# A change to a kernel

A Trainium2 kernel in raw Bass for eight cores. Each change is traced through the code before it is run; then its result is given, and at the end why.

## The inputs

From the reference program:

~~~python
D_MODEL = 1024
BATCH = 4
SEQ = 4096
DEPTH = 1
GRID_W = 64
HEAD_DIM = 64
D_ATTN = D_MODEL // 2
N_Q_HEADS = D_ATTN // HEAD_DIM
N_KV_HEADS = 2
Q_PER_KV = N_Q_HEADS // N_KV_HEADS
D_KV = N_KV_HEADS * HEAD_DIM
Q_BLOCK = 128
ROPE_THETA = 10000.0
AXIS_DIM = HEAD_DIM // 2
N_FREQ = AXIS_DIM // 2
D_LRU = D_MODEL // 2
LRU_BLOCKS = 8
LRU_BLOCK_W = D_LRU // LRU_BLOCKS
LRU_C = 8.0
CONV_W = 4
CONV_PAD = (2, 1)
N_DIR = 2
D_MIX = D_ATTN + D_LRU
D_IN = D_ATTN + 2 * D_KV + 2 * D_LRU
D_FF = 4 * D_MODEL
D_PLE = 256
NORM_EPS = 1e-6
def setup_inputs(seed: int = 0) -> dict:
    key = jax.random.key(seed)
    ks = jax.random.split(key, 24)
    f32 = jnp.float32
    nrm = lambda k, shape, s: jax.random.normal(k, shape, f32) * s
    gain = lambda k, shape: 1.0 + 0.02 * jax.random.normal(k, shape, f32)
    u = jax.random.uniform(ks[12], (DEPTH, N_DIR, D_LRU), f32, 0.9, 0.999)
    a0 = u ** (1.0 / LRU_C)
    lam = jnp.log(a0) - jnp.log1p(-a0)
    return {
        "x": nrm(ks[0], (BATCH, SEQ, D_MODEL), 1.0),
        "p": nrm(ks[1], (DEPTH, BATCH, SEQ, D_PLE), 1.0),
        "mix_norm": gain(ks[2], (DEPTH, D_MODEL)),
        "w_in": nrm(ks[3], (DEPTH, D_MODEL, D_IN), D_MODEL ** -0.5),
        "q_norm": gain(ks[4], (DEPTH, HEAD_DIM)),
        "k_norm": gain(ks[5], (DEPTH, HEAD_DIM)),
        "conv_w": nrm(ks[6], (DEPTH, CONV_W, D_LRU), CONV_W ** -0.5),
        "conv_b": nrm(ks[7], (DEPTH, D_LRU), 0.01),
        "lru_wa": nrm(ks[8], (DEPTH, N_DIR, LRU_BLOCKS, LRU_BLOCK_W, LRU_BLOCK_W), LRU_BLOCK_W ** -0.5),
        "lru_ba": nrm(ks[9], (DEPTH, N_DIR, D_LRU), 0.01),
        "lru_wx": nrm(ks[10], (DEPTH, N_DIR, LRU_BLOCKS, LRU_BLOCK_W, LRU_BLOCK_W), LRU_BLOCK_W ** -0.5),
        "lru_bx": nrm(ks[11], (DEPTH, N_DIR, D_LRU), 0.01),
        "lru_lambda": lam,
        "attn_out_norm": gain(ks[13], (DEPTH, D_ATTN)),
        "lru_out_norm": gain(ks[14], (DEPTH, D_LRU)),
        "w_out": nrm(ks[15], (DEPTH, D_MIX, D_MODEL), D_MIX ** -0.5),
        "mlp_norm": gain(ks[16], (DEPTH, D_MODEL)),
        "w_up": nrm(ks[17], (DEPTH, D_MODEL, D_FF), D_MODEL ** -0.5),
        "w_down": nrm(ks[18], (DEPTH, D_FF, D_MODEL), D_FF ** -0.5),
        "ple_norm": gain(ks[19], (DEPTH, D_MODEL)),
        "w_ple_gate": nrm(ks[20], (DEPTH, D_MODEL, D_MODEL), D_MODEL ** -0.5),
        "w_ple_proj": nrm(ks[21], (DEPTH, D_PLE, D_MODEL), D_PLE ** -0.5),
        "final_norm": gain(ks[22], (D_MODEL,)),
    }
~~~

## The kernel

This version passes the check below. Parts that the changes do not touch are left out, as marked.

~~~python
import numpy as np
import concourse.bass as bass
import concourse.mybir as mybir
from concourse.bass_utils import run_bass_kernel_spmd
F32 = mybir.dt.float32
BF16 = mybir.dt.bfloat16
ALU = mybir.AluOpType
AF = mybir.ActivationFunctionType
AX = mybir.AxisListType
D = 1024
S_FULL = 4096
TOK = 2048
D_IN = 1792
# ... lines 14 to 18 left out
P_MIX, P_MLP, P_PLE, P_CONV, P_CONVB, P_LBA, P_LBX, P_LAM, P_AG, P_LG, P_FG = 0, 8, 16, 24, 44, 48, 56, 64, 72, 76, 80
M_NB, M_TMP, M_THI, M_TLO, M_HBA, M_HBX, M_HCL = 16, 17, 24, 44, 64, 72, 80
class T:
# ... lines 22 to 28 left out
    def c(self, lo, hi, p0=0, np_=128):
        return self.v(lo, [[1, hi - lo]], p0, np_)
    def full(self):
        return self.c(0, self.ncols)
    def rev(self, off, n):
        return self.v(off + n - 1, [[-1, n]])
class Place:
    def __init__(self, nc, at, end):
        self.nc, self.at, self.end = nc, at, end
    def take(self, name, ncols, dt):
        t = T(self.nc, name, ncols, dt, self.at)
        self.at += (ncols * (4 if dt == F32 else 2) + 63) // 64 * 64
        assert self.at <= self.end, (name, self.at, self.end)
        return t
class Count:
    def __init__(self, sem):
        self.sem, self.n = sem, 0
    def on(self, inst):
        inst.then_inc(self.sem, 1)
# ... lines 48 to 125 stand in the diff
def last_use(w):
    k, i = divmod(w, 20)
    p = PIECES[i]
    return USE[(p[0], k) + p[1:]]
def build_program():
# ... lines 131 to 145 left out
    w_in_v = w_in.rearrange("(c p) n -> p c n", p=128)
    xT_v = xT_d.rearrange("(c p) n -> p c n", p=128)
    out_v = out_d.rearrange("(c p) n -> p c n", p=128)
    END = 229344
    K = Place(nc, 16512, END)
# ... lines 151 to 154 left out
    prm = K.take("prm", 96, F32)
# ... lines 156 to 162 left out
    GX = [K.take(f"GX{i}", TOK, BF16) for i in range(4)]
    PT = [K.take(f"PT{i}", 1024, BF16) for i in range(4)]
    dn = [K.take(f"dn{i}", 512, F32) for i in range(2)]
    y0_at = K.at
    y0 = [K.take(f"y0{i}", 512, F32) for i in range(4)]
    ysq_at = K.at
    ysq = [K.take(f"ysq{i}", 512, BF16) for i in range(4)]
    WP = K.take("WP", 2048, BF16)
    r0 = K.at
# ... lines 172 to 179 stand in the diff
    winf = A.take("winf", 8 * 1024, BF16)
    GCq = [A.take(f"GCq{i}", 256, F32) for i in range(2)]
    GSq = [A.take(f"GSq{i}", 256, F32) for i in range(2)]
    GCk = [A.take(f"GCk{i}", 256, F32) for i in range(2)]
    GSk = [A.take(f"GSk{i}", 256, F32) for i in range(2)]
# ... lines 185 to 200 left out
    wsf = [A4.take(f"wsf{c}", 1024, F32) for c in range(8)]
    C = Place(nc, c0, END)
# ... lines 203 to 215 stand in the diff
    rlt = [T(nc, f"rlt{i}", 512, F32, xcb_at + i * 2048) for i in range(2)]
    AT = T(nc, "AT", 32 * 512, BF16, r0)
# ... lines 218 to 231 left out
    def PS(bank, off, dims, p0=0, np_=128):
        st = psf.ap[0][0]
        return bass.AP(psf.tensor, psf.offset + p0 * st + bank * 512 + off, [[st, np_]] + [list(d) for d in dims])
    def PSB(bank, off, dims, p0=0, np_=128):
# ... lines 236 to 251 stand in the diff
    s_qk, s_exp, s_pv, s_ud, s_ua, s_y0, s_ysq = (sem("s_qk"), sem("s_exp"), sem("s_pv"), sem("s_ud"), sem("s_ua"),
                                                  sem("s_y0"), sem("s_ysq"))
    s_fp, s_fa, s_fd = sem("s_fp"), sem("s_fa"), sem("s_fd")
    s_dg, s_gelu, s_xcb, s_aa, s_a2, s_sqt, s_scan, s_yl, s_ylq, s_rl, s_yln = (
        sem("s_dg"), sem("s_gelu"), sem("s_xcb"), sem("s_aa"), sem("s_a2"), sem("s_sqt"), sem("s_scan"), sem("s_yl"),
        sem("s_ylq"), sem("s_rl"), sem("s_yln"))
    d_cv = [sem(f"d_cv{i}") for i in range(20)]
    d_ring, d_hx, d_pb, d_out = [sem(f"d_ring{i}") for i in range(N_RING)], sem("d_hx"), sem("d_pb"), sem("d_out")
# ... lines 260 to 263 left out
    def fm_before(blk):
        return 8 * blk if blk <= 4 else 32 + 4 * (blk - 4)
    with nc.Block() as block:
        @block.sync
        def _(e):
            def tabs(blk):
                sl, gl = blk % 2, blk * 512
                if blk >= 2:
                    e.wait_ge(s_tab, blk - 1)
                e.dma_start(out=tabC[sl].v(0, [[64, 4], [1, 64]]),
                            in_=ropeC[gl:gl + 512, :].rearrange("(t p) f -> p t f", p=128)).then_inc(d_tab[sl], 16)
                e.dma_start(out=tabS[sl].v(0, [[64, 4], [1, 64]]),
                            in_=ropeS[gl:gl + 512, :].rearrange("(t p) f -> p t f", p=128)).then_inc(d_tab[sl], 16)
            e.dma_start(out=prm.full(), in_=prm_d[:, :]).then_inc(d_prm, 16)
            e.dma_start(out=gq.full(), in_=gqk.partition_broadcast(128)).then_inc(d_prm, 16)
            for c in range(8):
# ... lines 280 to 286 stand in the diff
                if tb:
                    e.wait_ge(s_fd, EMPTIED[USE["out", tb - 1, 7]][1])
                e.dma_start(out=HX.v(0, [[512, 8], [1, 512]]),
                            in_=xT_v[:, :, tb * 512:(tb + 1) * 512]).then_inc(d_hx, 16)
            def stores(tb):
                for d in range(8):
# ... lines 293 to 299 stand in the diff
                if tb == 0:
                    e.wait_ge(d_cv[i], 16)
                if w >= N_RING:
                    e.wait_ge(s_fp, last_use(w - N_RING) + 1)
# ... lines 304 to 311 left out
        def _(e):
# ... lines 313 to 316 left out
            def square(out, in_):
                return e.tensor_tensor(out=out, in0=in_, in1=in_, op=ALU.mult)
# ... lines 319 to 322 left out
            e.wait_ge(q.sem, q.n)
            q.on(e.affine_select(out=identf.full(), in_=identf.full(), pattern=[[-1, 128]],
                                 compare_op=ALU.not_equal, fill=1.0, base=0, channel_multiplier=1))
            e.wait_ge(q.sem, q.n)
            e.tensor_copy(out=identb.full(), in_=identf.full()).then_inc(s_const, 1)
            for i in range(8):
                i_ = e.memset(VX[i].v(64, [[192, 4], [1, 64]]), 1.0)
# ... lines 330 to 365 stand in the diff
                    i_ = square(ylq[tb % 2].c(cc * 512, (cc + 1) * 512), YLF[cc].c(tb * 512, (tb + 1) * 512))
                i_.then_inc(s_ylq, 1)
            def y_sq(u):
                if u >= 4:
                    e.wait_ge(s_fp, USE["assq", u // 4 - 1] + 1)
                e.wait_ge(s_y0, u + 1)
                square(ysq[u % 4].full(), y0[u % 4].full()).then_inc(s_ysq, 1)
# ... lines 373 to 386 left out
            def down(tb, d, part):
                if part == 3:
                    if d == 0:
                        e.wait_ge(s_fp, USE["hssq", tb, 0] + 1)
                    e.wait_ge(s_h2, 8 * tb + d + 1)
                    h_sq(d)
            def proj(tb, d):
                if d == 0:
                    e.wait_ge(s_fp, USE["hssq", tb, 1] + 1)
# ... lines 396 to 405 stand in the diff
                if u[0] in todo:
                    todo[u[0]](*u[1:])
        @block.tensor
        def _(e):
# ... lines 410 to 416 stand in the diff
                    i_ = mm(PS(6, 0, [[1, 512]]), ones.full(), sqx.c(c * 512, (c + 1) * 512), c == 0, c == 7)
                i_.then_inc(s_ssq, 1)
            def cols(blk):
                e.wait_ge(s_l, blk + 1)
                for i in range(4):
                    i_ = mm(PS(6, i, [[1, 1]]), lb[blk % 2].c(i * 128, (i + 1) * 128, np_=1), onef.c(0, 1, np_=1), True, True)
                i_.then_inc(s_cpe, 1)
# ... lines 424 to 430 left out
                        e.transpose(out=PSB(7, g * 128, [[1, 128]]), in_=qr.c(g * 128, (g + 1) * 128), identity=identb.full())
                e.transpose(out=PSB(7, 512, [[1, 128]]), in_=qr.c(512, 640), identity=identb.full()).then_inc(s_qt, 1)
# ... lines 433 to 438 stand in the diff
                    i_ = mm(PS(4 + n % 2, 0, [[1, 512]]), winf.c(c * 1024 + j * 128, c * 1024 + (j + 1) * 128),
                            xT[blk % 3].c(c * 512, (c + 1) * 512), c == 0, c == 7)
                i_.then_inc(s_fm, 1)
            def qkv(t):
                blk, i = t // 4, t % 4
                x_, b0 = xT[blk % 3], (t % 2) * 2
                if i == 0:
                    e.wait_ge(d_xT[blk % 3], 16 * (blk // 3 + 1))
# ... lines 447 to 449 left out
                for c in range(8):
                    if t == 0:
                        e.wait_ge(s_winq, c + 1)
                    if own(blk):
                        mm(PS(b0, 0, [[1, 512]]), x_.c(c * 512 + i * 128, c * 512 + (i + 1) * 128),
                           winq.c(c * 768, c * 768 + 512), c == 0, c == 7)
                    i_ = mm(PS(b0 + own(blk), 0, [[1, 256]]), x_.c(c * 512 + i * 128, c * 512 + (i + 1) * 128),
                            winq.c(c * 768 + 512, c * 768 + 768), c == 0, c == 7)
# ... lines 458 to 468 stand in the diff
                    fm_group(blk, 2 * i, n + 2 * i)
# ... lines 470 to 477 stand in the diff
            def qk(n):
                qb, g, kt = n // 128, (n // 32) % 4, n % 32
                if n >= 2:
                    e.wait_ge(s_exp, n - 1)
                for h2 in range(2):
                    i_ = mm(PS(2 * (n % 2) + h2, 0, [[1, 512]]),
                            KT[kt // 4].c((kt % 4) * 128, (kt % 4 + 1) * 128, p0=64 * h2, np_=64),
                            QT[qb].c(g * 512, (g + 1) * 512, p0=64 * h2, np_=64), True, True)
                i_.then_inc(s_qk, 1)
            def pv(n):
                u, kt = n // 32, n % 32
                e.wait_ge(s_exp, n + 1)
                if kt == 0 and u >= 1:
                    e.wait_ge(s_ud, 2 * u)
                    e.wait_ge(s_ua, 2 * u)
                for h2 in range(2):
                    vo = (kt % 4) * 192 + 64 * h2
                    i_ = mm(PS(4 + h2, 0, [[1, 512]]), VX[kt // 4].c(vo, vo + 128),
# ... lines 496 to 519 stand in the diff
                e.wait_ge(s_ylq, tb + 1)
                for cc in range(4):
                    i_ = mm(FB(u), ones.full(), ylq[tb % 2].c(cc * 512, (cc + 1) * 512), cc == 0, cc == 3)
                i_.then_inc(s_fp, 1)
            def assq(tb):
# ... lines 525 to 547 left out
            def hssq(tb, k):
# ... lines 549 to 554 left out
            def up(tb, j):
# ... lines 556 to 564 left out
            def down(tb, d, part):
# ... lines 566 to 577 left out
            def pgate(tb, d):
# ... lines 579 to 587 left out
            def proj(tb, d):
# ... lines 589 to 595 left out
                i_.then_inc(s_fp, 1)
            todo = {"conv": conv, "gate": gate, "lssq": lssq, "assq": assq, "out": out, "hssq": hssq, "up": up,
                    "down": down, "pgate": pgate, "proj": proj}
            e.wait_ge(s_qke, 32)
            e.wait_ge(s_fme, 48)
            e.wait_ge(s_vx, 32)
# ... lines 602 to 620 stand in the diff
        def _(e):
            q = Count(q_act)
            def act(out, in_, func, **kw):
                return e.activation(out=out, in_=in_, func=func, **kw)
            loaded = []
            def table(*names):
                if not loaded or loaded[-1] not in names:
                    e.preload_act_table_set(TABLES[names[0]])
                    loaded.append(names[0])
# ... lines 630 to 635 left out
            def squares(blk, half):
                if half == 0:
                    e.wait_ge(d_xT[blk % 3], 16 * (blk // 3 + 1))
                    if blk:
                        e.wait_ge(s_ssq, blk)
                for c in range(4 * half, 4 * half + 4):
                    i_ = act(sqx.c(c * 512, (c + 1) * 512), xT[blk % 3].c(c * 512, (c + 1) * 512), AF.Square)
                if half:
                    i_.then_inc(s_sqx, 1)
            def logs(blk):
                e.wait_ge(s_ssq, blk + 1)
                if blk >= 2:
                    e.wait_ge(s_cpe, blk - 1)
                    e.wait_ge(s_fme, fm_before(blk - 1))
                act(lb[blk % 2].full(), PS(6, 0, [[1, 512]]), AF.Ln, scale=1.0 / D, bias=EPS).then_inc(s_l, 1)
                e.wait_ge(s_l, blk + 1)
                act(sb[blk % 2].full(), lb[blk % 2].full(), AF.Exp, scale=-0.5).then_inc(s_s, 1)
            def columns(blk):
                e.wait_ge(s_cpe, blk + 1)
                act(colS[blk % 2].full(), PS(6, 0, [[1, 4]]), AF.Exp, scale=-0.5)
                act(colE[blk % 2].full(), PS(6, 0, [[1, 4]]), AF.Exp, bias=float(np.log(EPS))).then_inc(s_col, 1)
            def part1(t):
# ... lines 658 to 660 left out
                so, lo = (0, 0) if o else (512, 8)
# ... lines 662 to 667 left out
                act(VX[blk].v(i * 192, [[128, 2], [1, 64]]), PS(b0, vo, [[64, 2], [1, 64]]), AF.Copy,
                    scale=colS[blk % 2].c(i, i + 1)).then_inc(s_vx, 1)
                e.wait_ge(s_ss, t + 1)
                q.on(act(sstb[k].c(10 + lo, 20), sstb[k].c(lo, 10), AF.Ln, scale=1.0 / 64, bias=colE[blk % 2].c(i, i + 1)))
                e.wait_ge(q.sem, q.n)
                act(sstb[k].c(20 + lo, 30), sstb[k].c(10 + lo, 20), AF.Exp, scale=-0.5).then_inc(s_srt, 1)
            def part2(t):
                blk, i = t // 4, t % 4
                e.wait_ge(s_qt, t + 1)
# ... lines 677 to 682 stand in the diff
                e.wait_ge(d_wsq[c], 16)
# ... lines 684 to 704 stand in the diff
                if n >= 4:
                    e.wait_ge(s_pv, n - 3)
                table("tanh", "ln")
                act(PT[n % 4].full(), PS(2 * (n % 2), 0, [[1, 1024]]), AF.Exp, scale=SCALE,
                    bias=misc.c(M_NB, M_NB + 1)).then_inc(s_exp, 1)
            def sums_out(u):
                e.wait_ge(s_pv, 32 * u + 32)
                if u >= 4:
                    e.wait_ge(s_yan, 4 * (u // 4))
                if u >= 2:
# ... lines 715 to 742 stand in the diff
                e.wait_ge(s_fp, USE[u] + 1)
                if tb >= 2:
                    e.wait_ge(s_yln, 4 * (tb - 1))
                act(rlt[tb % 2].full(), FB(u), AF.Ln, scale=1.0 / 512, bias=EPS).then_inc(s_fa, 1)
                e.wait_ge(s_fa, EMPTIED[USE[u]][1])
                act(rlt[tb % 2].full(), rlt[tb % 2].full(), AF.Exp, scale=-0.5).then_inc(s_rl, 1)
            def root(u, ri, scale, power):
                e.wait_ge(s_fp, USE[u] + 1)
# ... lines 751 to 753 left out
            def assq(tb):
# ... lines 755 to 760 left out
            def hssq(tb, k):
# ... lines 762 to 769 left out
            def up(tb, j):
# ... lines 771 to 775 left out
            def h_bf(gcol, d):
                act(hb.c(d * 512, (d + 1) * 512), H.c(d * 512, (d + 1) * 512), AF.Copy,
                    scale=prm.c(gcol + d, gcol + d + 1)).then_inc(s_hb, 1)
            def out_after(tb, d):
                if d == 0 and tb:
                    e.wait_ge(s_fp, USE["pgate", tb - 1, 7] + 1)
                e.wait_ge(s_fd, EMPTIED[USE["out", tb, d]][1])
                h_bf(P_MLP, d)
            def down_after(tb, d, part):
                if part == 3:
                    e.wait_ge(s_h2, 8 * tb + d + 1)
                    h_bf(P_PLE, d)
            def pgate_after(tb, d):
# ... lines 789 to 809 stand in the diff
            q = Count(q_dve)
            def tt(out, in0, in1, op):
                return e.tensor_tensor(out=out, in0=in0, in1=in1, op=op)
            def ts(out, in0, s1, op0):
                return e.tensor_scalar(out=out, in0=in0, scalar1=s1, scalar2=None, op0=op0)
            def stt(out, in0, scalar, in1, op0, op1):
                return e.scalar_tensor_tensor(out=out, in0=in0, scalar=scalar, in1=in1, op0=op0, op1=op1)
            def sync(inst):
                e.wait_ge(q.sem, q.on(inst))
# ... lines 819 to 831 left out
            def tabs(blk):
                sl = blk % 2
# ... lines 834 to 840 left out
            def part1(t):
                blk, i, k = t // 4, t % 4, t % 2
                o, sl = own(blk), blk % 2
# ... lines 844 to 865 left out
                n_ = q.on(tt(t2.v(512, [[64, 2], [32, 2], [1, 32]]), qn.v(576, [[-64, 2], [32, 2], [1, 32]]),
# ... lines 867 to 869 left out
                e.wait_ge(q.sem, n_)
                if o:
                    tt(qr.v(0, [[32, 2], [64, 8], [1, 32]]), sq_.v(0, [[256, 2], [32, 8], [1, 32]]),
                       t2.v(0, [[256, 2], [32, 8], [1, 32]]), ALU.add)
                tt(qr.v(512, [[32, 2], [64, 2], [1, 32]]), sq_.v(512, [[64, 2], [32, 2], [1, 32]]),
                   t2.v(512, [[64, 2], [32, 2], [1, 32]]), ALU.add).then_inc(s_qr, 1)
            def fm_out(blk, j, n):
# ... lines 877 to 891 stand in the diff
            tabs(0)
            for t in range(32):
# ... lines 894 to 896 left out
                part1(t)
                n = fm_before(blk)
                if own(blk):
                    fm_out(blk, 2 * i, n + 2 * i)
# ... lines 901 to 908 stand in the diff
                e.tensor_copy(out=y0[u % 4].c(0, 512, np_=64), in_=PS(4, 0, [[1, 512]], np_=64)).then_inc(s_ud, 1)
            def recip(u, k):
                if k == 0:
                    e.wait_ge(s_ua, 2 * u + 2)
                    e.wait_ge(s_ud, 2 * u + 2)
                q.on(e.reciprocal(out=dn[u % 2].c(k * 128, (k + 1) * 128), in_=dn[u % 2].c(k * 128, (k + 1) * 128)))
# ... lines 915 to 960 stand in the diff
            def assq(tb):
# ... lines 962 to 964 left out
                for g in range(4):
                    stt(yan[g].full(), y0[g].full(), prm.c(P_AG + g, P_AG + g + 1), rr[0].full(), ALU.mult,
                        ALU.mult).then_inc(s_yan, 1)
# ... lines 968 to 979 left out
            def down(tb, d, part):
# ... lines 981 to 992 left out
            def pgate(tb, d):
# ... lines 994 to 1001 left out
            def proj(tb, d):
# ... lines 1003 to 1008 left out
            def hssq(tb, k):
                if k == 2:
                    e.wait_ge(s_r, 4 * tb + 4)
                    e.wait_ge(s_h3, 8 * tb + 8)
                    for d in range(8):
                        stt(ot[d].full(), h(d), prm.c(P_FG + d, P_FG + d + 1), rr[1].full(), ALU.mult, ALU.mult).then_inc(s_o, 1)
            todo = {"conv": conv, "gmul": gmul, "scan": scan, "comb": comb, "lssq": lssq, "assq": assq, "out": out,
# ... lines 1016 to 1032 stand in the diff
                if before and before[0] in after:
                    after[before[0]](*before[1:])
                before = u
    return nc
def _rope_tables_local(t):
# ... lines 1038 to 1040 left out
    col = (pos % 64).astype(np.float32)
# ... lines 1042 to 1046 left out
    C = np.concatenate([cs.reshape(S_FULL, 32), cs.reshape(S_FULL, 32)], axis=1)
# ... lines 1048 to 1058 left out
def prep_inputs(inp):
# ... lines 1060 to 1076 left out
    cols = np.concatenate([qcols, kcols, np.arange(640, D_IN)])
# ... lines 1078 to 1105 left out
    for t in range(2):
# ... lines 1107 to 1112 left out
        prm = np.zeros((128, 96), np.float32)
# ... lines 1114 to 1116 left out
        for cc in range(4):
# ... lines 1118 to 1129 left out
        wbd = np.zeros((16, 128, 128), np.float32)
# ... lines 1131 to 1166 left out
~~~

## The check

Each version is built for the chip and then run in the instruction-level simulator with its race detector on. The run must end, and the outputs must be finite and agree with the reference within bounds. A version can fail by a data race, a semaphore race, a deadlock, NaN or inf, wrong values, a read of memory that it has not written, or a refusal by the build. The simulator fills memory that was never written with NaN and refuses most reads of bytes that still belong to an earlier tile.

## Change 1, to the kernel above

~~~diff
--- before.py
+++ after.py
@@ -48,78 +48,79 @@
         self.n += 1
         return self.n
 NIT = 512
-GATES = [(cc, e, sl) for cc in range(4) for e, sl in ((1, 0), (1, 1), (1, 0), (1, 1), (0, 1), (0, 0))]
-CONVS = [(0, 3, 0), (0, 2, 1)]
-for cc_ in range(4):
-    CONVS += [(cc_, 1, 0), (cc_, 0, 1)] + ([(cc_ + 1, 3, 0), (cc_ + 1, 2, 1)] if cc_ < 3 else [])
+def place_of(cc, p):
+    i = (7 - p) % 4
+    return i if cc % 2 == 0 else 3 - i
+CONVS = [(cc_, 7 - i_, place_of(cc_, 7 - i_)) for cc_ in range(4) for i_ in range(8)]
+GATES = [(cc_, 1, 7 - i_, place_of(cc_, 7 - i_)) if i_ < 8 else (cc_, 0, i_ - 8, place_of(cc_, i_ - 8))
+         for cc_ in range(4) for i_ in range(12)]
+CONV_OF = [g_ // 12 * 8 + (g_ % 12 if g_ % 12 < 8 else 15 - g_ % 12) for g_ in range(48)]
+N_SET = 9
+ROOTS = 6
+def reader_before(n):
+    first = min(g for g in range(48) if CONV_OF[g] == n)
+    return max([g for g in range(first) if GATES[g][3] == CONVS[n][2]] + [-1])
 def lru_units():
-    us = []
-    def conv(n):
-        us.extend(("conv", n, half) for half in range(2))
-    def gate(g):
-        us.extend(("gate", g, ty, half) for ty in range(2) for half in range(2))
-        us.append(("gmul", g))
-    def roots(g):
-        us.append(("sqrt", g))
-        us.extend([("scan", g), ("scan", g + 1)])
-    conv(0)
-    conv(1)
-    us.append(("gelu",))
-    for cc in range(4):
-        g = cc * 6
-        gate(g)
-        gate(g + 1)
-        conv(cc * 4 + 2)
-        conv(cc * 4 + 3)
-        roots(g)
-        gate(g + 2)
-        gate(g + 3)
-        roots(g + 2)
-        gate(g + 4)
-        gate(g + 5)
-        if cc < 3:
-            conv(cc * 4 + 4)
-            conv(cc * 4 + 5)
-        roots(g + 4)
-        us.append(("comb", cc))
+    us = [("conv", n) for n in range(3)]
+    convs, roots = 3, 0
+    for g in range(48):
+        us.append(("gate", g, 0))
+        if convs < 32 and CONV_OF[min(g + 3, 47)] == convs:
+            us.append(("conv", convs))
+            convs += 1
+        us += [("gate", g, 1), ("gmul", g)]
+        if g == 47 or (g % ROOTS == 0 and g):
+            us.append(("sqrt", roots, roots + ROOTS))
+            for k in range(roots, roots + ROOTS):
+                us.append(("scan", k))
+                if k % 12 >= 8:
+                    us.append(("comb", k // 12, k % 12 - 8))
+            roots += ROOTS
     us.extend(("lssq", tb) for tb in range(4))
     return us
 def tail_units(tb):
-    us = [("assq", tb)]
+    us = [("assq", tb), ("gap", 4.3)]
     us += [("out", tb, d) for d in range(8)]
-    us += [("hssq", tb, 0)]
-    us += [("up", tb, j) for j in range(32)]
+    us += [("gap", 1.5)]
+    us += [("up", tb, j) for j in range(4)] + [("hssq", tb, 0)] + [("up", tb, j) for j in range(4, 32)]
     us += [("down", tb, d, part) for d in range(8) for part in range(4)]
-    us += [("hssq", tb, 1), ("pgate", tb, 0)]
+    us += [("gap", 3.0), ("hssq", tb, 1), ("pgate", tb, 0)]
     for d in range(1, 8):
         us += [("pgate", tb, d), ("proj", tb, d - 1)]
-    us += [("proj", tb, 7), ("hssq", tb, 2)]
+    us += [("proj", tb, 7), ("gap", 2.5), ("hssq", tb, 2)]
     return us
-COST = {"conv": 1.5, "gate": 0.97, "gmul": 0.0, "sqrt": 4.8, "scan": 0.0, "comb": 0.5, "gelu": 2.0, "lssq": 2.0,
+COST = {"conv": 0.75, "gate": 0.9, "gmul": 0.0, "sqrt": 6.2, "scan": 0.0, "comb": 0.0, "lssq": 2.0,
         "assq": 0.86, "out": 1.72, "hssq": 1.72, "up": 1.72, "down": 1.72, "pgate": 1.72, "proj": 0.43}
 EMPTIES = {"conv": "d", "gate": "a", "lssq": "a", "assq": "a", "out": "d", "hssq": "a", "up": "a", "down": "d",
            "pgate": "d", "proj": "d"}
-WINDOWS = [(lru_units(), 0, 122)] + [(tail_units(tb), 128 * (tb + 1) + 6, min(128 * (tb + 2) + 6, NIT)) for tb in range(3)]
-SLOTS = [[] for _ in range(NIT)]
+PAIRS = NIT // 2
+THIRD = tail_units(2)
+CUT = THIRD.index(("down", 2, 6, 0))
+WINDOWS = [(lru_units(), 0, 61), (tail_units(0), 67, 131), (tail_units(1), 131, 195), (THIRD[:CUT], 195, 256)]
+SLOTS = [[] for _ in range(PAIRS)]
 for us_, lo_, hi_ in WINDOWS:
-    tot_, sum_ = sum(COST[u_[0]] for u_ in us_), 0.0
-    for u_ in us_:
-        SLOTS[min(hi_ - 1, lo_ + int((hi_ - lo_) * sum_ / tot_))].append(u_)
-        sum_ += COST[u_[0]]
-LAST = tail_units(3)
+    costs_ = [u_[1] if u_[0] == "gap" else COST[u_[0]] for u_ in us_]
+    tot_, sum_ = sum(costs_), 0.0
+    for u_, c_ in zip(us_, costs_):
+        if u_[0] != "gap":
+            SLOTS[min(hi_ - 1, lo_ + int((hi_ - lo_) * sum_ / tot_))].append(u_)
+        sum_ += c_
+LAST = [u_ for u_ in THIRD[CUT:] + tail_units(3) if u_[0] != "gap"]
 UNITS = [u_ for s_ in SLOTS for u_ in s_] + LAST
-USE, EMPTIED = {}, []
-for u_ in UNITS:
+USE, EMPTIED, BANK, USE_BEFORE = {}, [], [], []
+for i_, u_ in enumerate(UNITS):
     if u_[0] in EMPTIES:
         if u_[0] == "down" and u_[3]:
             USE[u_] = USE[u_[:3] + (0,)]
             continue
-        USE[u_] = len(EMPTIED)
+        USE[u_] = k_ = len(EMPTIED)
         e_ = EMPTIES[u_[0]]
         EMPTIED.append((e_, 1 + sum(1 for x_, _ in EMPTIED if x_ == e_)))
-GATE_POS = {u_[1]: i_ for i_, u_ in enumerate(UNITS) if u_[0] == "gmul"}
-CONV_POS = {u_[1]: i_ for i_, u_ in enumerate(UNITS) if u_[0] == "conv"}
-CONV_OF = [max(n_ for n_ in CONV_POS if CONVS[n_][2] == GATES[g_][2] and CONV_POS[n_] < GATE_POS[g_]) for g_ in range(24)]
+        if i_ < len(UNITS) - len(LAST):
+            BANK.append(6 + k_ % 2)
+        else:
+            BANK.append((6, 7, 0, 1, 2, 3)[k_ % 6])
+        USE_BEFORE.append(max([j_ for j_ in range(k_) if BANK[j_] == BANK[k_]] + [-1]))
 PIECES = [("out", 3), ("out", 7)] + [("up", 4 * s_ + 3) for s_ in range(8)] + [("down", d_, 3) for d_ in range(8)] + [
     ("pgate", 3), ("pgate", 7)]
 N_RING = 3
@@ -172,8 +173,9 @@
     A = Place(nc, r0, END)
     XR = [A.take(f"XR{i}", 4100, BF16) for i in range(4)]
     c0 = A.at
+    xT = [None, None, A.take("xT2", 8 * 512, BF16)]
+    A.at += 6144
     sqx = A.take("sqx", 8 * 512, BF16)
-    xT = [None, None, A.take("xT2", 8 * 512, BF16)]
     xT[0] = A.take("xT0", 8 * 512, BF16)
     xT[1] = A.take("xT1", 8 * 512, BF16)
     winq = A.take("winq", 8 * 768, BF16)
@@ -203,13 +205,13 @@
     dg = C.take("dg", 40 * 128, BF16)
     wbd = C.take("wbd", 16 * 128, BF16)
     xc_at = C.at
-    xc = [C.take(f"xc{i}", 1024, F32) for i in range(2)]
+    xc = [C.take(f"xc{i}", 512, F32) for i in range(4)]
     xcb_at = C.at
-    xcb = [C.take(f"xcb{i}", 1024, BF16) for i in range(2)]
-    LR = [C.take(f"lr{i}", 1024, F32) for i in range(4)]
-    LA = [C.take(f"la{i}", 1024, F32) for i in range(4)]
-    LI = [C.take(f"li{i}", 1024, F32) for i in range(4)]
-    HF = [C.take(f"HF{i}", 1024, F32) for i in range(2)]
+    xcb = [C.take(f"xcb{i}", 512, BF16) for i in range(4)]
+    LR = [C.take(f"lr{i}", 512, F32) for i in range(N_SET)]
+    LA = [C.take(f"la{i}", 512, F32) for i in range(N_SET)]
+    LI = [C.take(f"li{i}", 512, F32) for i in range(N_SET)]
+    HF = [C.take(f"HF{i}", 512, F32) for i in range(2)]
     HB = C.take("HB", 2048, F32)
     YLF = [T(nc, f"YLF{i}", TOK, F32, r0 + i * 8256) for i in range(4)]
     ylq = [T(nc, f"ylq{i}", 4 * 512, BF16, xc_at + i * 4096) for i in range(2)]
@@ -236,16 +238,17 @@
         st = psb.ap[0][0]
         return bass.AP(psb.tensor, psb.offset + p0 * st + bank * 1024 + off, [[st, np_]] + [list(d) for d in dims])
     def FB(u):
-        return PS(6 + USE[u] % 2, 0, [[1, 512]])
+        return PS(BANK[USE[u]], 0, [[1, 512]])
     def sem(name):
         return nc.alloc_semaphore(name)
     d_prm, d_wbd, d_wp = sem("d_prm"), sem("d_wbd"), sem("d_wp")
-    d_wsq, d_wsf = [sem(f"d_wsq{c}") for c in range(8)], [sem(f"d_wsf{c}") for c in range(8)]
+    d_wsq, d_wsf, d_wsg = ([sem(f"d_wsq{c}") for c in range(8)], [sem(f"d_wsf{c}") for c in range(8)],
+                           [sem(f"d_wsg{c}") for c in range(8)])
     d_xT, d_tab = [sem(f"d_xT{i}") for i in range(3)], [sem(f"d_tab{i}") for i in range(2)]
     s_const, s_pads, s_lam, s_msc, s_winq, s_winf = (sem("s_const"), sem("s_pads"), sem("s_lam"), sem("s_msc"),
                                                      sem("s_winq"), sem("s_winf"))
     q_act, q_dve, q_pool = sem("q_act"), sem("q_dve"), sem("q_pool")
-    s_sqx, s_ssq, s_l, s_s, s_cpe, s_col = sem("s_sqx"), sem("s_ssq"), sem("s_l"), sem("s_s"), sem("s_cpe"), sem("s_col")
+    s_sqx, s_sqp, s_ssq, s_l, s_s, s_cpe, s_col = sem("s_sqx"), sem("s_sqp"), sem("s_ssq"), sem("s_l"), sem("s_s"), sem("s_cpe"), sem("s_col")
     s_tab, s_qkv, s_sq, s_vx, s_ss, s_srt, s_qn, s_qr = (sem("s_tab"), sem("s_qkv"), sem("s_sq"), sem("s_vx"),
                                                          sem("s_ss"), sem("s_srt"), sem("s_qn"), sem("s_qr"))
     s_qt, s_qke, s_fm, s_fme = sem("s_qt"), sem("s_qke"), sem("s_fm"), sem("s_fme")
@@ -280,7 +283,9 @@
                 e.dma_start(out=wsq[c].full(), in_=w_in_v[:, c, 0:768]).then_inc(d_wsq[c], 16)
             tabs(0)
             for c in range(8):
-                e.dma_start(out=wsf[c].full(), in_=w_in_v[:, c, 768:D_IN]).then_inc(d_wsf[c], 16)
+                e.dma_start(out=wsf[c].c(0, 512), in_=w_in_v[:, c, 768:1280]).then_inc(d_wsf[c], 16)
+            for c in range(8):
+                e.dma_start(out=wsf[c].c(512, 1024), in_=w_in_v[:, c, 1280:D_IN]).then_inc(d_wsg[c], 16)
             for blk in range(1, 8):
                 tabs(blk)
             def x_load(tb):
@@ -293,7 +298,7 @@
                     e.wait_ge(s_o, 8 * tb + d + 1)
                     e.dma_start(out=out_v[:, d, tb * 512:(tb + 1) * 512], in_=ot[d].full()).then_inc(d_out, 16)
             e.wait_ge(s_yln, 16)
-            e.wait_ge(s_scan, 24)
+            e.wait_ge(s_scan, 48)
             x_load(0)
             for w in range(80):
                 tb, i = divmod(w, 20)
@@ -330,36 +335,41 @@
             i_.then_inc(s_const, 1)
             e.wait_ge(s_winq, 8)
             x_load(1)
+            e.wait_ge(s_winf, 16)
             x_load(2)
-            e.wait_ge(s_winf, 8)
             for i in range(4):
                 e.memset(XR[i].c(0, 2), 0.0)
                 e.memset(XR[i].c(4098, 4100), 0.0).then_inc(s_pads, 1)
+            def squares(blk):
+                e.wait_ge(d_xT[blk % 3], 16 * (blk // 3 + 1))
+                e.wait_ge(s_ssq, blk)
+                for c in range(8):
+                    i_ = square(sqx.c(c * 512, (c + 1) * 512), xT[blk % 3].c(c * 512, (c + 1) * 512))
+                i_.then_inc(s_sqp, 1)
             for blk in range(3, 8):
                 e.wait_ge(s_fm, fm_before(blk - 2))
                 x_load(blk)
+                if blk >= 6:
+                    squares(blk - 1)
             e.wait_ge(s_fm, fm_before(6))
-            e.wait_ge(s_ssq, 8)
             e.dma_start(out=wbd.v(0, [[128, 16], [1, 128]]), in_=wbd_d.rearrange("(k p) m -> p k m", p=128)).then_inc(d_wbd, 16)
+            squares(7)
             e.wait_ge(s_tab, 8)
             e.dma_start(out=WP.full(), in_=w_proj[:, :]).then_inc(d_wp, 16)
             for i in range(20):
                 e.dma_start(out=wbf_d[i * 128:(i + 1) * 128, :], in_=wst_d[i * 128:(i + 1) * 128, :]).then_inc(d_cv[i], 16)
-            def conv(n, half):
-                cc, tb, slot = CONVS[n]
-                if half == 0:
-                    return
-                e.wait_ge(s_fd, EMPTIED[USE["conv", n, 1]][1])
-                if n >= 2:
-                    g = max(g for g in range(24) if CONV_OF[g] < n and GATES[g][2] == slot)
-                    e.wait_ge(s_fp, USE["gate", g, 1, 1] + 1)
+            def conv(n):
+                slot = CONVS[n][2]
+                e.wait_ge(s_fd, EMPTIED[USE["conv", n]][1])
+                if reader_before(n) >= 0:
+                    e.wait_ge(s_fp, USE["gate", reader_before(n), 1] + 1)
                 e.tensor_copy(out=xcb[slot].full(), in_=xc[slot].full()).then_inc(s_xcb, 1)
             def gmul(g):
                 e.wait_ge(s_aa, g + 1)
-                square(LR[g % 4].full(), LA[g % 4].full()).then_inc(s_a2, 1)
+                square(LR[g % N_SET].full(), LA[g % N_SET].full()).then_inc(s_a2, 1)
             def lssq(tb):
                 if tb == 0:
-                    e.wait_ge(s_yl, 4)
+                    e.wait_ge(s_yl, 16)
                 if tb >= 2:
                     e.wait_ge(s_fp, USE["lssq", tb - 2] + 1)
                 for cc in range(4):
@@ -396,10 +406,10 @@
                 e.wait_ge(s_h3, 8 * tb + d + 1)
                 h_sq(d)
             todo = {"conv": conv, "gmul": gmul, "lssq": lssq, "out": out, "down": down, "proj": proj}
-            for n in range(NIT + 8):
-                if n >= 37 and (n - 37) % 32 == 0:
-                    y_sq((n - 37) // 32)
-                for u in SLOTS[n] if n < NIT else []:
+            for m in range(PAIRS + 3):
+                if m >= 18 and (m - 18) % 16 == 0:
+                    y_sq((m - 18) // 16)
+                for u in SLOTS[m] if m < PAIRS else []:
                     if u[0] in todo:
                         todo[u[0]](*u[1:])
             for u in LAST:
@@ -410,7 +420,10 @@
             def mm(out, lhsT, rhs, start, stop):
                 return e.matmul(out, lhsT=lhsT, rhs=rhs, start=start, stop=stop)
             def ssq(blk):
-                e.wait_ge(s_sqx, blk + 1)
+                if blk < 5:
+                    e.wait_ge(s_sqx, blk + 1)
+                else:
+                    e.wait_ge(s_sqp, blk - 4)
                 if blk:
                     e.wait_ge(s_col, blk)
                 for c in range(8):
@@ -433,6 +446,8 @@
             def fm_group(blk, j, n):
                 if n == 0:
                     e.wait_ge(s_winf, 8)
+                if n == 4:
+                    e.wait_ge(s_winf, 16)
                 if n >= 2:
                     e.wait_ge(s_fme, n - 1)
                 for c in range(8):
@@ -458,11 +473,12 @@
                 i_.then_inc(s_qkv, 1)
             e.wait_ge(s_const, 1)
             ssq(0)
-            cols(0)
             for t in range(32):
                 blk, i = t // 4, t % 4
                 qkv(t)
-                if blk < 7 and i == 2:
+                if i == 0:
+                    cols(blk)
+                if blk < 7 and i == 3:
                     ssq(blk + 1)
                 n = fm_before(blk)
                 if own(blk):
@@ -470,8 +486,6 @@
                     fm_group(blk, 2 * i + 1, n + 2 * i + 1)
                 else:
                     fm_group(blk, i, n + i)
-                if blk < 7 and i == 3:
-                    cols(blk + 1)
                 if t >= 1:
                     qk_transpose(t - 1)
             qk_transpose(31)
@@ -496,24 +510,24 @@
                             PT[n % 4].c(512 * h2, 512 * h2 + 512), kt == 0, kt == 31)
                 i_.then_inc(s_pv, 1)
             def bank_free(k):
-                if k >= 2:
-                    by, n = EMPTIED[k - 2]
+                if USE_BEFORE[k] >= 0:
+                    by, n = EMPTIED[USE_BEFORE[k]]
                     e.wait_ge(s_fa if by == "a" else s_fd, n)
-            def conv(n, half):
-                cc, tb, slot = CONVS[n]
-                u = ("conv", n, half)
+            def conv(n):
+                cc, p, slot = CONVS[n]
+                u = ("conv", n)
                 bank_free(USE[u])
                 for k in range(10):
-                    o = tb * 1024 + half * 512 + k // 2
+                    o = p * 512 + k // 2
                     i_ = mm(FB(u), dg.c((cc * 10 + k) * 128, (cc * 10 + k + 1) * 128), XR[cc].c(o, o + 512), k == 0, k == 9)
                 i_.then_inc(s_fp, 1)
-            def gate(g, ty, half):
-                cc, d, slot = GATES[g]
-                u = ("gate", g, ty, half)
+            def gate(g, ty):
+                cc, d, p, slot = GATES[g]
+                u = ("gate", g, ty)
                 bank_free(USE[u])
                 e.wait_ge(s_xcb, CONV_OF[g] + 1)
                 k = ((d * 2 + ty) * 4 + cc) * 128
-                mm(FB(u), wbd.c(k, k + 128), xcb[slot].c(half * 512, half * 512 + 512), True, True).then_inc(s_fp, 1)
+                mm(FB(u), wbd.c(k, k + 128), xcb[slot].full(), True, True).then_inc(s_fp, 1)
             def lssq(tb):
                 u = ("lssq", tb)
                 bank_free(USE[u])
@@ -602,19 +616,20 @@
             e.wait_ge(s_qn, 32)
             e.wait_ge(s_col, 8)
             e.wait_ge(s_const, 2)
-            e.wait_ge(s_dg, 1)
+            e.wait_ge(s_dg, 4)
             e.wait_ge(s_pads, 4)
             e.wait_ge(d_wbd, 16)
             qk(0)
-            for n in range(NIT):
-                if n + 1 < NIT:
-                    qk(n + 1)
-                if n >= 1:
-                    pv(n - 1)
-                for u in SLOTS[n]:
+            qk(1)
+            for m in range(PAIRS):
+                if m + 1 < PAIRS:
+                    qk(2 * m + 2)
+                    qk(2 * m + 3)
+                pv(2 * m)
+                pv(2 * m + 1)
+                for u in SLOTS[m]:
                     if u[0] in todo:
                         todo[u[0]](*u[1:])
-            pv(NIT - 1)
             for u in LAST:
                 todo[u[0]](*u[1:])
         @block.scalar
@@ -677,6 +692,12 @@
                 if own(blk):
                     act(QT[blk].v(i * 128, [[512, 4], [1, 128]]), PSB(7, 0, [[128, 4], [1, 128]]), AF.Copy)
                 act(KT[blk].c(i * 128, (i + 1) * 128), PSB(7, 512, [[1, 128]]), AF.Copy).then_inc(s_qke, 1)
+            def gelu():
+                e.wait_ge(s_fme, fm_before(4))
+                table("gelu")
+                for cc in range(4):
+                    act(GX[cc].full(), GX[cc].full(), AF.Gelu).then_inc(s_gelu, 1)
+                table("ln")
             squares(0, 0)
             squares(0, 1)
             for c in range(8):
@@ -684,21 +705,27 @@
                 act(winq.c(c * 768, (c + 1) * 768), wsq[c].full(), AF.Copy, scale=prm.c(P_MIX + c, P_MIX + c + 1)).then_inc(s_winq, 1)
             logs(0)
             columns(0)
-            for c in range(8):
-                e.wait_ge(d_wsf[c], 16)
-                act(winf.c(c * 1024, (c + 1) * 1024), wsf[c].full(), AF.Copy, scale=prm.c(P_MIX + c, P_MIX + c + 1)).then_inc(s_winf, 1)
+            for part, d_ws in ((0, d_wsf), (1, d_wsg)):
+                for c in range(8):
+                    e.wait_ge(d_ws[c], 16)
+                    act(winf.c(c * 1024 + part * 512, c * 1024 + part * 512 + 512), wsf[c].c(part * 512, part * 512 + 512),
+                        AF.Copy, scale=prm.c(P_MIX + c, P_MIX + c + 1)).then_inc(s_winf, 1)
+                if part == 0:
+                    part1(0)
             for t in range(32):
                 blk, i = t // 4, t % 4
-                part1(t)
-                if blk < 7:
-                    if i < 2:
-                        squares(blk + 1, i)
-                    elif i == 2:
-                        logs(blk + 1)
+                if i == 0 and t:
+                    columns(blk)
+                if t:
+                    part1(t)
+                if blk < 4 and i >= 2:
+                    squares(blk + 1, i - 2)
+                if blk < 7 and i == 3:
+                    logs(blk + 1)
                 if t >= 1:
                     part2(t - 1)
-                if blk < 7 and i == 3:
-                    columns(blk + 1)
+                if t == 19:
+                    gelu()
             part2(31)
             def exp(n):
                 e.wait_ge(s_qk, n + 1)
@@ -715,28 +742,24 @@
                     e.wait_ge(s_y0, u - 1)
                 act(dn[u % 2].c(0, 512, p0=64, np_=64), PS(5, 0, [[1, 512]], np_=64), AF.Copy).then_inc(s_ua, 1)
                 act(y0[u % 4].c(0, 512, p0=64, np_=64), PS(5, 0, [[1, 512]], p0=64, np_=64), AF.Copy).then_inc(s_ua, 1)
-            def gelu():
-                table("gelu")
-                for cc in range(4):
-                    act(GX[cc].full(), GX[cc].full(), AF.Gelu).then_inc(s_gelu, 1)
-            def gate(g, ty, half):
-                cc, d, slot = GATES[g]
-                u, k, col = ("gate", g, ty, half), g % 4, d * 4 + cc
-                if g >= 4:
-                    e.wait_ge(s_scan, g - 3)
+            def gate(g, ty):
+                cc, d, p, slot = GATES[g]
+                u, k, col = ("gate", g, ty), g % N_SET, d * 4 + cc
+                if g >= N_SET:
+                    e.wait_ge(s_scan, g - N_SET + 1)
                 e.wait_ge(s_fp, USE[u] + 1)
                 table("tanh")
-                act((LR, LI)[ty][k].c(half * 512, half * 512 + 512), FB(u), AF.Tanh, scale=0.5,
+                act((LR, LI)[ty][k].full(), FB(u), AF.Tanh, scale=0.5,
                     bias=misc.c((M_HBA, M_HBX)[ty] + col, (M_HBA, M_HBX)[ty] + col + 1)).then_inc(s_fa, 1)
-                if ty and half:
-                    e.wait_ge(s_fa, EMPTIED[USE["gate", g, 0, 1]][1])
+                if ty:
+                    e.wait_ge(s_fa, EMPTIED[USE["gate", g, 0]][1])
                     act(LA[k].full(), LR[k].full(), AF.Exp, scale=misc.c(M_HCL + col, M_HCL + col + 1),
                         bias=misc.c(M_HCL + col, M_HCL + col + 1)).then_inc(s_aa, 1)
-            def sqrt(g):
+            def sqrt(lo, hi):
                 table("sqrt")
-                for k in (g, g + 1):
+                for k in range(lo, hi):
                     e.wait_ge(s_a2, k + 1)
-                    act(LR[k % 4].full(), LR[k % 4].full(), AF.Sqrt, scale=-1.0, bias=1.0).then_inc(s_sqt, 1)
+                    act(LR[k % N_SET].full(), LR[k % N_SET].full(), AF.Sqrt, scale=-1.0, bias=1.0).then_inc(s_sqt, 1)
             def lssq(tb):
                 u = ("lssq", tb)
                 table("ln")
@@ -789,21 +812,22 @@
                 e.wait_ge(s_fd, EMPTIED[USE["pgate", tb, d]][1])
                 table("tanh")
                 act(gz[d % 2].full(), gz[d % 2].full(), AF.Tanh, scale=0.5).then_inc(s_gz, 1)
-            todo = {"gelu": gelu, "gate": gate, "sqrt": sqrt, "lssq": lssq, "assq": assq, "hssq": hssq, "up": up}
+            todo = {"gate": gate, "sqrt": sqrt, "lssq": lssq, "assq": assq, "hssq": hssq, "up": up}
             after = {"out": out_after, "down": down_after, "pgate": pgate_after}
-            e.wait_ge(s_fme, 48)
             e.wait_ge(s_msc, 1)
             before = None
-            for n in range(NIT + 1):
-                if n < NIT:
-                    exp(n)
-                if n >= 32 and n % 32 == 0:
-                    sums_out(n // 32 - 1)
-                for u in (SLOTS[n - 1] if n else []) + (LAST if n == NIT else []):
+            for m in range(PAIRS + 1):
+                if m < PAIRS:
+                    exp(2 * m)
+                if m and m % 16 == 0:
+                    sums_out(m // 16 - 1)
+                if m < PAIRS:
+                    exp(2 * m + 1)
+                for u in (SLOTS[m - 1] if m else []) + (LAST if m == PAIRS else []):
+                    if before and before[0] in after:
+                        after[before[0]](*before[1:])
                     if u[0] in todo:
                         todo[u[0]](*u[1:])
-                    if before and before[0] in after:
-                        after[before[0]](*before[1:])
                     before = u
         @block.vector
         def _(e):
@@ -877,15 +901,14 @@
                 e.wait_ge(s_fm, n + 1)
                 e.wait_ge(s_s, blk + 1)
                 if n == 0:
-                    e.wait_ge(s_winf, 8)
+                    e.wait_ge(s_winf, 16)
                     e.wait_ge(s_winq, 8)
                 dst = XR[j].c(2 + blk * 512, 2 + (blk + 1) * 512) if j < 4 else GX[j - 4].c(blk * 512, (blk + 1) * 512)
                 tt(dst, PS(4 + n % 2, 0, [[1, 512]]), sb[blk % 2].full(), ALU.mult).then_inc(s_fme, 1)
-            def diagonals():
+            def diagonals(part):
                 e.wait_ge(s_fm, fm_before(6))
-                e.wait_ge(s_ssq, 8)
                 e.wait_ge(s_const, 1)
-                for k in range(20):
+                for k in range(5 * part, 5 * part + 5):
                     ts(dg.c(2 * k * 128, (2 * k + 1) * 128), identf.full(), misc.c(M_THI + k, M_THI + k + 1), ALU.mult)
                     i_ = ts(dg.c((2 * k + 1) * 128, (2 * k + 2) * 128), identf.full(), misc.c(M_TLO + k, M_TLO + k + 1), ALU.mult)
                 i_.then_inc(s_dg, 1)
@@ -901,8 +924,8 @@
                     fm_out(blk, 2 * i + 1, n + 2 * i + 1)
                 else:
                     fm_out(blk, i, n + i)
-                if t == 28:
-                    diagonals()
+                if 25 <= t < 29:
+                    diagonals(t - 25)
             def sums_out(u):
                 e.wait_ge(s_pv, 32 * u + 32)
                 e.tensor_copy(out=dn[u % 2].c(0, 512, np_=64), in_=PS(4, 0, [[1, 512]], p0=64, np_=64)).then_inc(s_ud, 1)
@@ -915,46 +938,52 @@
                 if k == 3:
                     e.wait_ge(q.sem, q.n)
                     tt(y0[u % 4].full(), y0[u % 4].full(), dn[u % 2].full(), ALU.mult).then_inc(s_y0, 1)
-            def conv(n, half):
-                cc, tb, slot = CONVS[n]
-                u = ("conv", n, half)
+            def conv(n):
+                cc, p, slot = CONVS[n]
+                u = ("conv", n)
                 e.wait_ge(s_fp, USE[u] + 1)
-                if n >= 2:
+                if n >= 4:
                     e.wait_ge(s_xcb, max(m for m in range(n) if CONVS[m][2] == slot) + 1)
                     e.wait_ge(q.sem, q.n)
-                ts(xc[slot].c(half * 512, half * 512 + 512), FB(u), prm.c(P_CONVB + cc, P_CONVB + cc + 1), ALU.add).then_inc(s_fd, 1)
+                ts(xc[slot].full(), FB(u), prm.c(P_CONVB + cc, P_CONVB + cc + 1), ALU.add).then_inc(s_fd, 1)
             def gmul(g):
-                cc, d, slot = GATES[g]
-                e.wait_ge(s_fa, EMPTIED[USE["gate", g, 1, 1]][1])
-                q.on(stt(LI[g % 4].full(), LI[g % 4].full(), 1.0, xc[slot].full(), ALU.add, ALU.mult))
-            SCANS = [(HF[1], 0, 0.0), (HF[0], 0, HF[1].c(0, 1)), (HB, 1024, HF[0].c(0, 1)), (HB, 0, HB.c(1024, 1025)),
-                     (HF[0], 0, 0.0), (HF[1], 0, HF[0].c(1023, 1024))]
+                cc, d, p, slot = GATES[g]
+                k = g % N_SET
+                e.wait_ge(s_fa, EMPTIED[USE["gate", g, 1]][1])
+                q.on(stt(LI[k].full(), LI[k].full(), 1.0, xc[slot].full(), ALU.add, ALU.mult))
             def scan(g):
-                d, k = GATES[g][1], g % 4
-                hout, ho, init = SCANS[g % 6]
+                cc, d, p, slot = GATES[g]
+                k = g % N_SET
+                if d == 1:
+                    hout, ho = (HF[p % 2], 0) if p >= 4 else (HB, p * 512)
+                    init = 0.0 if p == 7 else HF[(p + 1) % 2].c(0, 1) if p >= 3 else HB.c(p * 512 + 512, p * 512 + 513)
+                else:
+                    hout, ho = HF[p % 2], 0
+                    init = HF[(p - 1) % 2].c(511, 512) if p else 0.0
                 e.wait_ge(s_sqt, g + 1)
                 e.wait_ge(q.sem, q.n)
                 sync(stt(LI[k].full(), LI[k].full(), 0.5, LR[k].full(), ALU.mult, ALU.mult))
                 if g:
                     e.wait_ge(s_scan, g)
+                if g >= 12:
+                    e.wait_ge(s_yl, 4 * (g // 12 - 1) + 4 if d else 4 * (g // 12) + max(p - 1, 0))
                 if d == 0:
-                    o_, a_, u_ = hout.c(ho, ho + 1024), LA[k].full(), LI[k].full()
+                    o_, a_, u_ = hout.c(ho, ho + 512), LA[k].full(), LI[k].full()
                 else:
-                    o_, a_, u_ = hout.rev(ho, 1024), LA[k].rev(0, 1024), LI[k].rev(0, 1024)
+                    o_, a_, u_ = hout.rev(ho, 512), LA[k].rev(0, 512), LI[k].rev(0, 512)
                 e.tensor_tensor_scan(out=o_, data0=a_, data1=u_, initial=init, op0=ALU.mult,
                                      op1=ALU.add).then_inc(s_scan, 1)
-            def comb(cc):
-                e.wait_ge(s_scan, cc * 6 + 6)
-                e.wait_ge(s_gelu, cc + 1)
-                e.wait_ge(s_fp, USE["conv", cc * 4 + 3, 1] + 1)
-                for tb in range(2):
-                    lo, hi = tb * 1024, tb * 1024 + 1024
-                    sync(tt(HF[tb].full(), HF[tb].full(), HB.c(lo, hi), ALU.add))
-                    i_ = tt(YLF[cc].c(lo, hi), HF[tb].full(), GX[cc].c(lo, hi), ALU.mult)
-                i_.then_inc(s_yl, 1)
-                e.wait_ge(s_yl, cc + 1)
+            def comb(cc, p):
+                e.wait_ge(s_scan, cc * 12 + p + 9)
+                if p == 0:
+                    e.wait_ge(s_gelu, cc + 1)
+                    e.wait_ge(s_fp, USE["conv", cc * 8 + 7] + 1)
+                lo, hi = p * 512, p * 512 + 512
+                sync(tt(HB.c(lo, hi), HF[p % 2].full(), HB.c(lo, hi), ALU.add))
+                tt(YLF[cc].c(lo, hi), HB.c(lo, hi), GX[cc].c(lo, hi), ALU.mult).then_inc(s_yl, 1)
             def lssq(tb):
                 e.wait_ge(s_rl, tb + 1)
+                e.wait_ge(s_yl, 16)
                 for cc in range(4):
                     stt(GX[cc].c(tb * 512, (tb + 1) * 512), YLF[cc].c(tb * 512, (tb + 1) * 512),
                         prm.c(P_LG + cc, P_LG + cc + 1), rlt[tb % 2].full(), ALU.mult, ALU.mult).then_inc(s_yln, 1)
@@ -1016,17 +1045,18 @@
                     "down": down, "pgate": pgate, "proj": proj, "hssq": hssq}
             after = {"up": up_after}
             before = None
-            for n in range(NIT + 8):
-                if n >= 32 and n % 32 == 0:
-                    sums_out(n // 32 - 1)
-                for u in SLOTS[n] if n < NIT else []:
+            for m in range(PAIRS + 2):
+                if m and m % 16 == 0:
+                    sums_out(m // 16 - 1)
+                for u in SLOTS[m] if m < PAIRS else []:
                     if u[0] in todo:
                         todo[u[0]](*u[1:])
                     if before and before[0] in after:
                         after[before[0]](*before[1:])
                     before = u
-                if n >= 33 and (n - 33) % 32 < 4:
-                    recip((n - 33) // 32, (n - 33) % 32)
+                if m >= 16 and m % 16 < 2:
+                    recip(m // 16 - 1, 2 * (m % 16))
+                    recip(m // 16 - 1, 2 * (m % 16) + 1)
             for u in LAST:
                 if u[0] in todo:
                     todo[u[0]](*u[1:])
~~~

### Trace

**Step 1. The hunks, in order.**
- Schedule: units per 512-column piece; 32 convs, 48 gates, `N_SET = 9`, `ROOTS = 6`; slots per pair (256); `BANK` and `USE_BEFORE`; `LAST` uses banks 6,7,0–3.
- Layout: xT2 at `c0`, a 6144-byte gap, then sqx; xc and xcb become 4×512; LR/LA/LI are 9×512, HF 2×512.
- Semaphores: `d_wsg`, `s_sqp`.
- Sync: wsf is loaded in halves; `s_scan` 48.
- Pool: squares(5..7), xcb copies, gmul, y_sq per pair.
- PE: cols and ssq move; conv, gate, bank_free, pair loop; `s_dg` 4.
- ACT: winf halves, gelu at t=19, pair loop, handler order.
- DVE: diagonals in 4 parts, scan, comb, recip.

**Step 2. Slot rotation of xc/xcb.** For cc=0, convs 0–7 take slots 0,1,2,3,0,1,2,3; gates 8–11 reread convs 7,6,5,4 (slots 3,2,1,0). For cc=1 the slots reverse. Is a slot overwritten before its last reader? At g=1, conv 4 (slot 0) is emitted; its reader is g=0. At g=4, conv 7 (slot 3), reader 3. At g=9, conv 8 (slot 3), reader 8. At g=10, conv 9 (slot 2), reader 9. At g=12, conv 11 (slot 0), reader 11. Always the reader's `gmul` precedes, so `e.wait_ge(q.sem, q.n)` covers xc, `s_xcb` covers the copy, and `USE["gate", reader_before(n), 1]` covers xcb.

**Step 3. LR/LA/LI ring.** Gate g waits `s_scan >= g - 8`. Roots 0–5 run after gate 6, 6–11 after 12, …, 36–41 after 42, 42–47 after 47. Gate 12 needs scan 3, in the first group; gate 18 needs scan 9, in the second; gate 47 needs scan 38, issued after gate 42. No gate waits on a scan placed after it. LR passes tanh, Exp (`s_aa`), Pool square (`s_a2`), Sqrt (`s_sqt`), scan: each link has a wait.

**Step 4. Scan and comb.** d=1: p=7 writes HF[1], p=6 HF[0], …, p=4 HF[0]; p=3 writes HB[1536:2048] with initial HF[0][0]; p=2 starts from HB[1536]. d=0: p=0 writes HF[0], p=1 HF[1] from HF[0][511]. The values chain. Does p=2 overwrite HF[0] while comb 0 reads it? `sync(tt(HB...))` waits for that read. HB of the next cc waits `s_yl` 4·cc. For d=0, p=3 the wait is 4cc+2, and combs 0–2 precede it. YLF over XR waits conv 8cc+7, emitted before. Conv's last read ends at 3584+4+512 = 4100, inside XR.

**Step 5. sqx move.** dg+wbd take 10240+4096 = 14336 bytes, exactly xT2 plus the gap (8192+6144). sqx at +14336 lies exactly under xc (8192). Dropping `s_ssq` 8 from diagonals and wbd leaves `s_fm` 40. xT2's last readers are squares(5), qkv(20–23) and fm of block 5; PE passed `s_sqp` 1 before those matmuls, so `s_fm` 40 covers them. xc is first written after conv 0, behind ssq(7) on PE. `s_dg` reaches 4 at t=25..28.

**Step 6. Squares on Pool.** squares(5) follows x_load(6), waiting `s_fm` 32 and `s_ssq` 5; PE needs `s_sqp` 1 at t=19, after both. squares(6) needs `s_fm` 36, given at t=19; ssq(6) is at t=23. squares(7) needs 40, given at t=23; ssq(7) is at t=27. ACT supplies blocks 0–4 only, matching `blk < 5`. No cycle.

**Step 7. Phase-one order.** PE: ssq(0), qkv(0), cols(0). ACT gives `s_winq` before logs(0), so qkv(0) runs and columns(0) gets `s_cpe`. fm n=0..3 use winf columns below 512 (`s_winf` 8), n=4 waits 16. part1(0) sits between the halves; DVE's fm_out(0) waits 16, which ACT reaches after it. At t=3, ssq(1) waits squares(1,1), which ACT issues after part1(3), whose printed wait is `s_ss`, not a later transpose. Bank 6: cols(blk) waits `s_l`, ssq(blk+1) waits `s_col`. gelu waits `s_fme` 32, all of the own blocks. x_load(2) and the pads now wait `s_winf` 16. ACT's removed `s_fme` 48 remains on PE, ahead of every `s_qk` and `s_fp`.

**Step 8. Pair loop.** PE at m: qk(2m+2) waits `s_exp` 2m+1, qk(2m+3) waits 2m+2, then both pv. ACT at m+1 runs exp(2m+2), exp(2m+3) (needing `s_pv` 2m−1 and 2m) before SLOTS[m]. Could PE in SLOTS[m] wait on an ACT unit of the same slot? Those exps need only work issued before it, so it proceeds. At m=16, pv(32) waits `s_ud` 2 and `s_ua` 2; ACT's sums_out precedes exp(33), and DVE's needs SLOTS[15], which ACT runs after exp(33), whose qk was issued at m=15. Recip(u) ends at m=17+16u, y_sq(u) is at 18+16u; u=15 gives 257 and 258, inside ranges 258 and 259. y_sq(3) at 66 precedes assq(0) at 67.

**Step 9. Banks 0–3 in LAST.** Their first use has `USE_BEFORE` −1, so no wait there. Does exp(511) still read banks 2,3? `pv(511)` waits `s_exp` 512 on PE before LAST, and that closes the collision. Reuse waits through `EMPTIED`, whose counts follow unit order on ACT and DVE.

**Step 10. hssq(tb,0) after up 0–3.** Does ACT up wait on out_after(7)? PE's up(0) needs hb, and `after` now runs before `todo`, so out_after(tb,7) precedes up(tb,0). If DVE's `up_after(0)` waits for the norm root, ACT must reach hssq after four ups without needing a freed buffer; the bodies of up and up_after are left out, so the depth of that ring is not printed. PE frees banks through ACT only, so nothing printed closes a cycle.

**Step 11. Space and operands.** C changes by +6144 (sets) −4096 (HF) = +2048; A by +6144. Bases and lines 185–200 are left out, so the total cannot be formed. rlt (4096) still fits xcb, ylq (8192) fits xc. Pool squares read SBUF only, consistent with the Trainium skill's PSUM page, which bars GpSimd from PSUM. Nine semaphores are added.

**Step 12. Weighing.** No printed fault is found. The riskiest new access is LAST writing banks 0–3 after exp reads; `pv`'s `e.wait_ge(s_exp, n + 1)` closes it. What remains is unseen: the up ring and the space. The forecast is a pass, with a deadlock around up or a space refusal as the alternatives.

Verdict before the run: it passes the check (chance of passing: 72 in 100).

### Result

The version passed the check. It also gave the right result on a Trainium2 chip.

## Why change 1 passed

A near version deadlocked:

~~~text
DeadlockException: Deadlock detected!
simulate(): machine quiescent with 5 timeline(s) still parked — deadlock:
  Core 0: ACT waits for PE, PE waits for ACT.
  Core 0: ACT is stuck at I-10956 (EventSemaphore, just before kernel.py:639): s_fp (Sem167) is 141 and must be >= 142. PE I-3947 (Matmult, kernel.py:421) would add 1, but comes 8 instructions after I-3939, where PE is stuck; 262 more instructions would add to it.
  Core 0: PE is stuck at I-3939 (EventSemaphore, just before kernel.py:421): s_hb (Sem209) is 7 and must be >= 8. ACT I-10959 (Activation, kernel.py:639) would add 1, but comes 3 instructions after I-10956, where ACT is stuck; 56 more instructions would add to it.
[cut]
~~~

From that version to this one:

~~~diff
--- before.py
+++ after.py
@@ -825,8 +825,8 @@
                     exp(2 * m + 1)
                 for u in (SLOTS[m - 1] if m else []) + (LAST if m == PAIRS else []):
+                    if before and before[0] in after:
+                        after[before[0]](*before[1:])
                     if u[0] in todo:
                         todo[u[0]](*u[1:])
-                    if before and before[0] in after:
-                        after[before[0]](*before[1:])
                     before = u
         @block.vector
~~~

The place where the near version broke is ACT's loop over `SLOTS` and `LAST`. Change 1 puts four `up` units between the last `out` and `hssq(tb, 0)`. The unit after `("out", tb, 7)` is now `("up", tb, 0)`, while `out_after(tb, 7)` produces the eighth `s_hb` through `h_bf`.

The passing version runs `after[before[0]](*before[1:])` before `todo[u[0]](*u[1:])`, so that increment is issued before ACT waits for `up`'s matmuls.

The near version had these in the other order. For block 0, `s_fp` counts 32 convs, 96 gates, 4 `lssq`, 1 `assq` and 8 `out`, which is 141. ACT waits for 142, the first `up`. PE is stuck on `s_hb` 7 of 8, and the increment it needs is three instructions after ACT's wait. The message names both sides, and the two orders are the only difference.

In the kernel before change 1, `hssq(tb, 0)` stood between them, so the late `out_after` still ran ahead of `up`'s wait. The rule comes from the code and the message: a producer issued behind a blocking wait on its own engine cannot release that wait. PE's wait on `s_hb` is in a left-out body; the message shows it.

The trace in hindsight. Step 10 decided it: "out_after(tb,7) precedes up(tb,0)" is the line that holds, though step 12 names the writes to banks 0–3 as riskiest.

Step 10 also says "PE frees banks through ACT only". That is false: `bank_free` waits on `s_fa` or `s_fd`. The first `up` is use 141 on bank 7, whose previous use is 139, `out` 6, which `EMPTIES` marks "d".

Step 10's need for hb and its up ring, and step 7's part1 waits, rest on left-out bodies. The result settles the up ring and the space left open in steps 10 and 11.

To carry over. When a schedule change gives a unit a new successor, check whether a deferred handler on the same engine produces what that successor's blocking wait needs, and that it is issued ahead of that wait.
